# A change to a kernel

A Trainium2 kernel in raw Bass. Each change is traced through the code before it is run; then its result is given, and at the end why.

## The inputs

From the reference program:

~~~python
D_MODEL = 1024
BATCH = 1
SEQ = 512
DEPTH = 2
N_CONV_LAYERS = DEPTH // 2
N_ATTN_LAYERS = DEPTH - N_CONV_LAYERS
CONV_WIDTH = 3
HEAD_DIM = 64
N_HEADS = D_MODEL // HEAD_DIM
BRANCHES = ((128, 1), (512, 4), (2048, 16))
N_BRANCHES = len(BRANCHES)
Q_WIDTH = N_BRANCHES * N_HEADS * HEAD_DIM
D_FF = -(-8 * D_MODEL // (3 * 256)) * 256
ROPE_THETA = 10000.0
RMS_EPS = 1e-6
NEG_INF = -1e30
DEPTH_2 = 1
D_MIX = D_MODEL
N_Q_HEADS = 8
N_KV_HEADS = 2
Q_PER_KV = N_Q_HEADS // N_KV_HEADS
D_ATTN = N_Q_HEADS * HEAD_DIM
D_CONV = D_MIX - D_ATTN
CONV_WIDTH_2 = 31
WINDOW = 128
BLOCK = 128
N_BUCKETS = 32
MAX_EXACT = N_BUCKETS // 2
MAX_DISTANCE = 128
D_FF_2 = int(math.ceil(8 * D_MODEL / 3 / 256) * 256)
EPS = 1e-6
D_Q = N_Q_HEADS * HEAD_DIM
D_KV = N_KV_HEADS * HEAD_DIM
D_IN = D_Q + 2 * D_KV + 2 * D_CONV
_drawn_inputs = setup_inputs
def setup_inputs(seed=0):
    out = dict(first_inputs(seed))
    for name, value in second_inputs(seed + 1).items():
        if name != "x":
            out[name + "_2"] = value
    return out
def setup_inputs(seed=0):
    import zlib
    import numpy as np
    out = dict(_drawn_inputs(seed))
    spreads = {}
    factors = {'ffn_post_g_2': 3.055, 'conv_dw_b_2': 3.68, 'conv_ln_b_2': 7.568, 'attn_sinks_2': 8.0}
    for name, (base, spread) in spreads.items():
        noise = np.random.default_rng([zlib.crc32(name.encode()), seed]).standard_normal(out[name].shape)
        drawn = base * np.exp(spread * noise) if base else spread * noise
        out[name] = __import__('jax').numpy.asarray(drawn.astype(out[name].dtype))
    for name, factor in factors.items():
        out[name] = (out[name] * factor).astype(out[name].dtype)
    return out
~~~

## The kernel

This version passes the check below. Parts that the changes do not touch are left out, as marked.

~~~python
import itertools
import math
from contextlib import ExitStack
import numpy as np
import concourse.bass as bass
from concourse import mybir
F32 = mybir.dt.float32
F32R = mybir.dt.float32r
BF16 = mybir.dt.bfloat16
I32 = mybir.dt.int32
ACT = mybir.ActivationFunctionType
ALU = mybir.AluOpType
AX = mybir.AxisListType
P = 128
S = 512
D = 1024
KC = D // P
D_FF = 2816
FC = D_FF // P
HD = 64
# ... lines 21 to 24 left out
TAPS2 = 31
C2 = 512
CB = C2 // P
# ... lines 28 to 30 left out
UNIT = 2048
GROUP = 9
# ... lines 33 to 36 left out
CONV_OUT = CONV_IN + 12
FFN_A = CONV_OUT + 4
DOWN_A = FFN_A + FC
QKV = DOWN_A + FC // 2
ATT_OUT = QKV + 4 * GROUP
FFN_B = ATT_OUT + 4
DOWN_B = FFN_B + FC
IN2 = DOWN_B + FC // 2
# ... lines 45 to 48 left out
FFN_C = OUT2B + 2
DOWN_C = FFN_C + FC
UNITS = DOWN_C + FC // 2
# ... lines 52 to 64 left out
CDB = CDW + TAPS2 * CB
LNG = CDB + CB
LNB = LNG + CB
SINK = LNB + CB
# ... lines 69 to 74 stand in the diff
    def __init__(self, eng, sem):
        self.eng, self.sem, self.n, self.i, self.per = eng, sem, 0, None, 0
    def mark(self, ins):
        ins.then_inc(self.sem, 1)
        self.n += 1
# ... lines 80 to 82 left out
    def wait(self, back=0):
        self.eng.wait_ge(self.sem, self.value(back))
    def link(self, ins):
        self.mark(ins)
        self.wait()
# ... lines 88 to 121 left out
def program(nc, x_t, pos, w_all, par, par2, masks, ident_c, zr_c, rel, onehot, skew, out_t):
    ctx = ExitStack()
    with ctx:
        cursor = [-(-nc.sbuf_base // 32) * 32]
        def sb(name, shape, dt=F32, at=None):
            size = int(np.prod(shape[1:])) * (2 if dt == BF16 else 4)
            if at is None:
                at = cursor[0]
                cursor[0] += -(-size // 32) * 32
            assert at + size <= nc.sbuf_usable_end, (name, at + size)
            return nc.alloc_sbuf_tensor_at(name, shape, dt, offset=at)
# ... lines 133 to 135 left out
        w_raw = [sb(f"w_raw{p}", [P, UNIT]) for p in range(2)]
        w_hi = [sb(f"w_hi{p}", [P, UNIT], F32R) for p in range(2)]
        w_lo = [sb(f"w_lo{p}", [P, UNIT], F32R) for p in range(2)]
        x_hi_at = cursor[0]
        x_hi = sb("x_hi", [P, KC, S], F32R)
        x_lo = sb("x_lo", [P, KC, S], F32R)
        part = sb("part", [P, KC, S], at=x_hi_at)
        region = cursor[0]
# ... lines 144 to 149 stand in the diff
        mix_lo = sb("mix_lo", [P, KC, S], F32R, at=region + 2 * K16)
        tail = region + 3 * K16
        u1 = sb("u1", [P, 2, S + 2], at=tail)
        cg = sb("cg", [P, 2, S], at=tail + 4160)
        cv = sb("cv", [P, 2, S], at=tail + 4160 + 4096)
        o_t = sb("o_t", [P, KC, S], at=region)
# ... lines 156 to 159 left out
        v1s = [sb(f"v1s{b}", [P, 4, 2, 3 * HD], at=v_at + b * 4 * 2 * 3 * HD * 4) for b in range(3)]
# ... lines 161 to 165 left out
        u2 = sb("u2", [P, CB, S + 32], at=u2_at)
# ... lines 167 to 171 left out
        work = sb("work", [P, 6, S])
# ... lines 173 to 176 left out
        mask_b = sb("mask_b", [P, 3 * P], BF16)
        ident = sb("ident", [P, P])
        ident_b = sb("ident_b", [P, P], BF16)
# ... lines 180 to 184 left out
        ACC, TMP, RQ = 0, 3, 5
# ... lines 186 to 208 left out
        bank = [ctx.enter_context(nc.psum_tensor(f"bank{i}", [P, S], F32)) for i in range(8)]
# ... lines 210 to 212 left out
        unit_done = sem("unit_done")
# ... lines 214 to 225 left out
        y_done = sem("y_done")
        y_copied = sem("y_copied")
        ysq_done = sem("ysq_done")
        yacc_done = sem("yacc_done")
# ... lines 230 to 240 left out
        mix_ready = sem("mix_ready")
# ... lines 242 to 253 left out
        at_scores = sem("at_scores")
# ... lines 255 to 263 left out
        at_av = sem("at_av")
# ... lines 265 to 306 left out
        def parts_of(u):
            if not QKV <= u < ATT_OUT:
                return [(slice(0, UNIT), None)]
            lam = (u - QKV) % GROUP
# ... lines 311 to 315 left out
        def gain(col):
            return par_s[:, col:col + 1]
# ... lines 318 to 326 left out
        def _(sp):
            sp.dma_start(par_s[:], par).then_inc(par_loaded, 16)
            for n in range(PIECES):
                part, rows = piece(n), slice(2 * n, 2 * n + 2)
                for p in range(2):
                    sp.dma_start(w_raw[p][:, part], w_all[p][:, part]).then_inc(first_landed[n], 16)
# ... lines 333 to 339 left out
            with sp.Fori(1, UNITS // 2) as i:
                for p in range(2):
                    sp.wait_ge(w_split, 2 * i + (p - 1))
                    sp.dma_start(w_raw[p][:], w_all[2 * i + p]).then_inc(w_landed[p], 16)
            sp.wait_ge(w_split, UNITS - 2)
            sp.dma_start(w_raw[0][:], w_all[UNITS - 1]).then_inc(w_landed[0], 16)
# ... lines 346 to 350 left out
        def _(pool):
# ... lines 352 to 354 left out
            for n in range(8):
                pool.wait_ge(unit_done, CONV_IN + 4 + n)
                pool.dma_start(skew[n:n + 1], erow[n:n + 1, :].unsqueeze(1).to_broadcast([1, P, 384])).then_inc(skew_written, 16)
# ... lines 358 to 363 stand in the diff
        @block.scalar
        def _(act):
            order = SelfOrder(act, act_order)
# ... lines 367 to 379 stand in the diff
            def round_piece(u, n):
                if n == 0:
                    act.wait_ge(w_landed[u % 2], 16 * (u // 2))
                    act.wait_ge(unit_done, u - 1)
                round_parts(u, parts_of(u)[2 * n:2 * n + 2], n == 3)
            def rstd(stat, out, width, ready):
# ... lines 386 to 400 stand in the diff
                scale = 1.0 if PRE_GAIN[t] is None else gain(PRE_GAIN[t] + m)
                nc.scalar.activation(x_hi[:, m, :], h[:, m, :], ACT.Copy, scale=scale).then_inc(xhi_done, 1)
                if m >= 3:
                    act.wait_ge(xacc_done, 7 * t + m - 2)
# ... lines 405 to 411 stand in the diff
                for m in range(KC):
                    act.wait_ge(h_ready, KC * (t - 1) + m + 1)
                    pre_norm_block(t, m)
                pre_norm_rstd(t)
            def ffn(u0, ev, n, sil):
                def pair(l, i=None, first=False):
# ... lines 418 to 422 left out
                    for m in range(2):
                        act.wait_ge(fff_ready, run(i, 4, sil + l + m + 1))
                        c = l + m if i is None else 4 * i + (l + m)
                        nc.scalar.activation(ff_hi[:, c, :], work[:, 4 + m, :], ACT.Copy).then_inc(ffhi_done, 1)
                    round_unit(u0 + l + 3, i, 4)
                nc.scalar.preload_act_table(ACT.Silu)
                pair(0, first=True)
                with act.Fori(0, (FC - 2) // 4) as i:
# ... lines 431 to 440 stand in the diff
            act.wait_ge(consts_ready, 2)
            for n in range(PIECES):
                act.wait_ge(first_landed[n], 16 * 3)
                for p in range(2):
                    ins = nc.scalar.activation(w_hi[p][:, piece(n)], w_raw[p][:, piece(n)], ACT.Copy)
                    if n == PIECES - 1:
                        ins.then_inc(w_rounded, 1)
                    elif p:
# ... lines 449 to 452 left out
            for l in range(12):
                if l == 5:
# ... lines 455 to 460 stand in the diff
                        act.wait_ge(mixf_ready, b + 1)
# ... lines 462 to 469 stand in the diff
            down(DOWN_A)
            post_norm(2)
            pre_norm(2)
            def attend(group, pair, name):
                def cnt(per, n):
                    return pair_count(group, pair, per, n)
                if name[0] == "S":
                    it = int(name[1])
                    for a in range(2):
                        act.wait_ge(at_negmax, cnt(16, 2 * it + a + 1))
                        part = p_slot(it, a)[:, P if it == 0 else 0:256]
# ... lines 481 to 486 left out
                elif name == "V3":
                    for a in range(2):
                        act.wait_ge(at_av, cnt(16, 15 + a))
# ... lines 490 to 495 left out
            def move_qk(group):
                act.wait_ge(rope_done, 6 * group + 6)
                for half in range(2):
                    for j in range(4):
# ... lines 500 to 506 stand in the diff
            for g in range(1, 4):
                u0 = QKV + GROUP * g
                round_unit(u0)
                for kind, x, step in interleaved(6, 16):
                    if kind == "step":
                        attend(g - 1, x, step)
                    elif kind == "chunk" and step < 4:
# ... lines 514 to 517 left out
            def mix_hi_block(b):
                act.wait_ge(at_out, 2 * b + 3)
                nc.scalar.activation(mix_hi[:, b, :], o_t[:, b, :], ACT.Copy).then_inc(mixhi_done, 1)
# ... lines 521 to 524 left out
            for n, (pair, names) in enumerate(GROUP_STEPS):
                for name in names:
                    attend(3, pair, name)
                if n == 1:
                    round_unit(ATT_OUT + 1)
                if n == 0:
                    mix_hi_block(2)
# ... lines 532 to 537 stand in the diff
                    if m < KC - 1:
                        act.wait_ge(fill_done, m + 1)
                    else:
                        act.wait_ge(unit_done, ATT_OUT + 2)
                    nc.scalar.activation(part[:, m, :], bank[2 + m % 2][:], ACT.Copy).then_inc(fill_saved, 1)
                    if m == KC - 1:
                        round_unit(ATT_OUT + 2)
                elif n == FILL_B + 1:
# ... lines 546 to 552 stand in the diff
            down(DOWN_B)
            post_norm(4)
            pre_norm(4)
            act.wait_ge(par2_loaded, 16)
            for l in range(7):
# ... lines 558 to 563 left out
                if l == 4:
                    act.wait_ge(gated, 1)
                    nc.scalar.activation(u_hi[:], u2[:, PE_BLOCK, 0:PADDED],
                                         ACT.Copy).then_inc(uhi_done, 1)
# ... lines 568 to 576 left out
            def tile_hi(t):
                act.wait_ge(b_av, t + 1)
                nc.scalar.activation(mix_hi[:, 0:4, t * P:(t + 1) * P],
                                     bank[6][:].rearrange("p (b c) -> p b c", b=4),
                                     ACT.Copy).then_inc(mixhi_done, 1)
            exponentials(0)
            for t in range(4):
# ... lines 584 to 592 left out
                for n in range(4):
                    if n % 2 == 0:
                        act.wait_ge(b_trans, 2 * t + n // 2 + 1)
                    dst = pt2[:, n, :].rearrange("p (h k) -> p h k", h=2)[:, :, lo:256]
                    nc.scalar.activation(dst, bank[4 + n % 2][:].rearrange("p (h k) -> p h k", h=2)[:, :, lo:256],
                                         ACT.Copy).then_inc(b_ptcopy, 1)
# ... lines 599 to 603 left out
                elif t == 2:
                    act.wait_ge(unit_done, DIAG2 + 2)
# ... lines 606 to 610 left out
            nc.scalar.activation(work[:, 4, :], bank[0][:], ACT.Copy, scale=1.0 / C2).then_inc(ln_mean, 1)
            for b in range(CB):
                act.wait_ge(ln_cent, b + 1)
                nc.scalar.activation(ln_squares[:, 2 * b:2 * b + 2, :].rearrange("p a n -> p (a n)"),
                                     c2[:, b, :], ACT.Square).then_inc(ln_sq, 1)
            def save_part(n):
                act.wait_ge(part_done, n + 1)
                nc.scalar.activation(y[:, 4 + n, :], bank[2 + n % 2][:], ACT.Copy).then_inc(part_saved, 1)
            for n in range(2):
                save_part(n)
            nc.scalar.preload_act_table_set("natural_log_exp_and_others")
            act.wait_ge(ln_var, 1)
            rstd(bank[1][:], work[:, 5, :], C2, ln_r)
            for b in range(CB):
                act.wait_ge(ln_scaled, b + 1)
                nc.scalar.activation(c2[:, b, :], c2[:, b, :], ACT.Silu, bias=par2_s[:, LNB + b:LNB + b + 1],
# ... lines 627 to 632 stand in the diff
            round_unit(OUT2B)
            for m in range(4):
                if m < 3:
                    act.wait_ge(pw_done, m + 1)
                else:
# ... lines 638 to 644 stand in the diff
            down(DOWN_C)
            post_norm(6)
        @block.vector
        def _(dve):
            order = SelfOrder(dve, dve_order)
            v = nc.vector
            def rest_unit(u, i=None, per=0):
                p = u % 2
                dve.wait_ge(w_rounded, run(i, per, u + 1))
                rest_parts(u, parts_of(u), True)
            def rest_piece(u, n):
                if n == 0:
# ... lines 657 to 670 stand in the diff
                dve.wait_ge(xhi_done, KC * t + m + 1)
                hi = x_hi[:, m, :].bitcast(F32)
                if PRE_GAIN[t] is None:
                    ins = v.tensor_tensor(x_lo[:, m, :], h[:, m, :], hi, ALU.subtract)
                else:
                    ins = v.scalar_tensor_tensor(x_lo[:, m, :], h[:, m, :], gain(PRE_GAIN[t] + m), hi,
                                                 ALU.mult, ALU.subtract)
                ins.then_inc(x_ready, 1)
            def xadd(t, m):
                if m < 1:
                    return
                dve.wait_ge(xsq_done, KC * t + m + 1)
                if m > 1:
                    dve.wait_ge(xacc_done, 7 * t + m - 1)
# ... lines 685 to 696 stand in the diff
                    elif m < 4:
                        v.tensor_copy(y[:, m, :], bank[OUT2_BANK[m]][:]).then_inc(y_copied, 1)
# ... lines 699 to 716 stand in the diff
                order.wait()
                v.tensor_tensor(h[:, m, :], h[:, m, :], work[:, TMP + m % 2, :], ALU.add).then_inc(h_ready, 1)
# ... lines 719 to 735 left out
            def ffn(u0, ev, t, sil):
                def pair(l, i=None, first=False):
                    dve.wait_ge(unit_done, run(i, 4, u0 + l + 1))
# ... lines 739 to 743 left out
                    dve.wait_ge(unit_done, run(i, 4, u0 + l + 2))
# ... lines 745 to 748 left out
                    order.wait()
                    v.tensor_tensor(work[:, 4, :], work[:, 4, :], work[:, 2, :], ALU.mult).then_inc(fff_ready, 1)
                    dve.wait_ge(evac, run(i, 4, ev + l + 2))
                    v.tensor_tensor(work[:, 5, :], work[:, 5, :], work[:, 3, :], ALU.mult).then_inc(fff_ready, 1)
                    rest_unit(u0 + l + 3, i, 4)
                    for m in range(2):
                        dve.wait_ge(ffhi_done, run(i, 4, sil + l + m + 1))
                        c = l + m if i is None else 4 * i + (l + m)
                        v.tensor_tensor(ff_lo[:, c, :], work[:, 4 + m, :], ff_hi[:, c, :].bitcast(F32),
                                        ALU.subtract).then_inc(ff_ready, 1)
# ... lines 759 to 765 left out
            def down(u0):
                with dve.Fori(0, 4) as i:
# ... lines 768 to 773 stand in the diff
                    if n == PIECES - 1:
                        dve.wait_ge(w_rounded, p + 1)
                    elif p == 0:
                        dve.wait_ge(first_rounded, n + 1)
                    ins = v.tensor_tensor(w_lo[p][:, piece(n)], w_raw[p][:, piece(n)],
                                          w_hi[p][:, piece(n)].bitcast(F32), ALU.subtract)
# ... lines 780 to 790 left out
            v.tensor_copy(mask_b[:], mask_f[:]).then_inc(casts_ready, 1)
            v.tensor_copy(ident_b[:], ident[:]).then_inc(casts_ready, 1)
            dve.wait_ge(b_row, 1)
            v.tensor_scalar(erow[0:8, :], bank[2][0:8, 0:384], HD ** 0.5, None, ALU.mult).then_inc(b_rowcopied, 1)
            def rotary_angles():
                order.link(v.tensor_copy(work[:, 3, :], pos_i[:]))
                order.link(v.tensor_scalar(ang[:], work[:, 3, :], gain(INV_FREQ), None, ALU.mult))
                for n in range(2):
                    r = work[:, 4 + n, :]
                    order.link(v.tensor_scalar(turn[:], ang[:], 1.0 / (2 * math.pi), 0.25 * n, ALU.mult, ALU.add))
                    src = ang[:]
                    for part in (TWO_PI_1, TWO_PI_2, TWO_PI_3):
                        order.link(v.scalar_tensor_tensor(r, turn[:], -part, src, ALU.mult, ALU.add))
                        src = r
# ... lines 805 to 808 left out
            for l in range(12):
# ... lines 810 to 823 left out
                elif l % 3 == 1:
# ... lines 825 to 832 left out
                    order.wait()
                    for tap in range(TAPS1):
                        for m in range(2):
                            w = gain(CONVW + tap * KC + 2 * g3 + m)
                            src = u1[:, m, tap:tap + S]
                            if tap == 0:
                                ins = v.tensor_scalar(cv[:, m, :], src, w, None, ALU.mult)
                            else:
                                order.wait(1)
                                ins = v.scalar_tensor_tensor(cv[:, m, :], src, w, cv[:, m, :], ALU.mult, ALU.add)
                            order.mark(ins)
                else:
# ... lines 845 to 852 left out
                    order.wait()
                    dve.wait_ge(evac, l + 1)
                    for m in range(2):
                        v.tensor_tensor(cg[:, m, :], cg[:, m, :], cv[:, m, :], ALU.mult).then_inc(mixf_ready, 1)
                    for m in range(2):
                        c = 2 * g3 + m
                        dve.wait_ge(mixhi_done, c + 1)
                        v.tensor_tensor(mix_lo[:, c, :], cg[:, m, :], mix_hi[:, c, :].bitcast(F32),
# ... lines 861 to 867 stand in the diff
            transition(1)
            ffn(FFN_A, EV_FFN_A, 1, 0)
# ... lines 870 to 872 left out
            v.tensor_tensor(cos_t[:], cos_t[:], r_pre[:], ALU.mult)
            order.mark(v.tensor_tensor(sin_t[:], sin_t[:], r_pre[:], ALU.mult))
# ... lines 875 to 883 stand in the diff
                if group or lam:
                    dve.wait_ge(rope_done, 6 * group + lam)
                v.scalar_tensor_tensor(turned[:, 0, :], b[0][:], f, cos_t[:], ALU.mult, ALU.mult)
                return v.scalar_tensor_tensor(turned[:, 3, :], b[0][:], f, sin_t[:], ALU.mult, ALU.mult)
            def rotate_second(lam, b, group):
                br, is_k = lam // 2, lam % 2
                f = 1.0 if is_k else HD ** -0.5
                dst = [qk_next[:, 4 * br + 2 * is_k + n, :] for n in range(2)]
                if br:
                    dst = [d.rearrange("p (r n) -> p n r", r=4) for d in dst]
# ... lines 894 to 897 left out
                v.scalar_tensor_tensor(turned[:, 2, :], b[1][:], f, cos_t[:], ALU.mult, ALU.mult).then_inc(evac, 1)
                dve.wait_ge(evac, EV_QKV + EV_GROUP * group + lam + 1)
                v.tensor_tensor(dst[0], seen(0), seen(1), ALU.subtract)
                v.tensor_tensor(dst[1], seen(2), seen(3), ALU.add).then_inc(rope_done, 1)
            def take_v(br, t, src):
                src = src.rearrange("p (a c d) -> p a c d", a=2, c=2)
                col = r_col[:, (4 if br == 0 else 0) + t:(4 if br == 0 else 0) + t + 1]
                dst = v1s[br][:, t, :, :].rearrange("p a (c d) -> p a c d", c=3)[:, :, 0:3:2, :]
# ... lines 906 to 915 left out
            def attend(group, pair, name):
# ... lines 917 to 941 left out
                elif name[0] == "T":
# ... lines 943 to 945 left out
                    for a in range(2):
# ... lines 947 to 949 left out
                        if it < 4:
                            c = (256 - lo) // P
                            src = bank[4 + a][:, lo:256].rearrange("p (c i r) -> p c r i", c=c, r=4)
                            dst = pt[:, a, lo:256].rearrange("p (c r i) -> p c r i", c=c, r=4)
# ... lines 954 to 959 left out
                elif name == "FACTOR":
                    dve.wait_ge(at_c0, cnt(1, 1))
                    for j in range(4):
                        rows = slice(32 * j, 32 * j + 32)
                        dst = cm[rows, :].rearrange("p (r j a) -> p r j a", r=4, j=4)[:, :, j, :]
                        ins = v.tensor_copy(dst, c0[rows, :].rearrange("p (r a) -> p r a", r=4))
                    ins.then_inc(at_cm, 1)
                elif name == "FACTORPERM":
                    dve.wait_ge(at_perm, cnt(2, 2))
                    order.link(v.tensor_copy(c0n, bank[5][:, 0:8]))
                    for t in range(4):
                        lo = P if t == 0 else 0
                        for a in range(2):
                            dve.wait_ge(at_exp, cnt(16, 2 * t + a + 1))
                            v.tensor_scalar(p0[:, a, t, lo:256], p0[:, a, t, lo:256],
                                            c0n[:, 2 * t + a:2 * t + a + 1], None, ALU.mult).then_inc(at_scaled, 1)
                elif name == "OUT":
                    for a in range(2):
# ... lines 978 to 980 left out
                        dst = o_t[rows, blk, :].rearrange("p (n r) -> p r n", r=4)
                        v.tensor_tensor(dst, bank[6 + a][rows, :].rearrange("p (r n) -> p r n", r=4),
                                        ln_l[rows, a, :].rearrange("p (r n) -> p r n", r=4),
                                        ALU.mult).then_inc(at_out, 1)
            for lam in range(GROUP):
                if lam < 7:
                    dve.wait_ge(unit_done, QKV + lam + 1)
                if lam < 6:
# ... lines 989 to 995 stand in the diff
                    rest_unit(QKV + GROUP)
            for g in range(1, 4):
                u0 = QKV + GROUP * g
                if g > 1:
                    rest_unit(u0)
                dve.wait_ge(unit_done, u0)
                for kind, x, step in interleaved(6, 16):
# ... lines 1003 to 1007 left out
                    elif kind == "unit_end":
                        dve.wait_ge(unit_done, u0 + x + 1)
# ... lines 1010 to 1015 left out
                dve.wait_ge(unit_done, u0 + 7)
                take_v0()
                rest_unit(u0 + 8)
            rest_unit(ATT_OUT)
            dve.wait_ge(unit_done, ATT_OUT)
            def mix_lo_block(b):
                dve.wait_ge(mixhi_done, KC + b + 1)
                v.tensor_tensor(mix_lo[:, b, :], o_t[:, b, :], mix_hi[:, b, :].bitcast(F32),
                                ALU.subtract).then_inc(mix_ready, 1)
# ... lines 1025 to 1030 stand in the diff
                elif n == 2:
                    rest_unit(ATT_OUT + 1)
                elif n in (5, 7):
# ... lines 1034 to 1037 left out
                elif fill and fill[0] == 1:
# ... lines 1039 to 1041 left out
                    else:
                        dve.wait_ge(unit_done, ATT_OUT + 3)
                    dve.wait_ge(fill_saved, m + 1)
                    v.tensor_tensor(part[:, m, :], part[:, m, :], bank[2 + m % 2][:], ALU.add).then_inc(fill_added, 1)
                    if m == 1:
                        rest_unit(ATT_OUT + 3)
            for b in (6, 7):
                mix_lo_block(b)
            dve.wait_ge(fill_added, KC)
            transition(3)
# ... lines 1052 to 1058 stand in the diff
            dve.wait_ge(xr_ready, 5)
            early = [(tap, b) for tap in range(TAPS2) for b in range(2)]
            late = [(tap, 2) for tap in range(TAPS2)]
# ... lines 1062 to 1064 left out
            def conv_taps(n):
                for tap, b in [taps.pop(0) for _ in range(min(n, len(taps)))]:
                    w = par2_s[:, CDW + tap * CB + b:CDW + tap * CB + b + 1]
                    src = u2[:, b, tap:tap + S]
                    if tap == 0:
                        ins = v.tensor_scalar(c2[:, b, :], src, w, par2_s[:, CDB + b:CDB + b + 1], ALU.mult, ALU.add)
                    else:
                        order.wait(1)
                        ins = v.scalar_tensor_tensor(c2[:, b, :], src, w, c2[:, b, :], ALU.mult, ALU.add)
                    order.mark(ins)
            for l in range(7):
                dve.wait_ge(unit_done, IN2 + l + 1)
                b = banks_of(l)
                if l in (0, 2):
                    if l:
                        order.wait()
# ... lines 1081 to 1085 left out
                elif l in (4, 5):
                    order.mark(scaled(q2[:, 2 * (l - 4), :], b[0][:]))
                    scaled(q2[:, 2 * (l - 4) + 1, :], b[1][:]).then_inc(evac, 1)
                else:
                    order.mark(scaled(k2[:], b[0][:]))
# ... lines 1091 to 1096 stand in the diff
                    for m in range(2):
                        dve.wait_ge(sig_done, l + m)
                        ins = v.tensor_tensor(u2[:, l - 1 + m, TAPS2 - 1:TAPS2 - 1 + S], work[:, m, :],
                                              work[:, 4 + m, :], ALU.mult)
# ... lines 1101 to 1104 left out
                    order.wait()
                if 1 <= l < 6:
                    if l == 5:
                        dve.wait_ge(uhi_done, 1)
                        v.tensor_tensor(u_lo[:], u2[:, PE_BLOCK, 0:PADDED], u_hi[:].bitcast(F32),
                                        ALU.subtract).then_inc(ulo_done, 1)
# ... lines 1111 to 1122 left out
            def tile_lo(t):
                dve.wait_ge(mixhi_done, 2 * KC + t + 1)
                cols = slice(t * P, (t + 1) * P)
                v.tensor_tensor(mix_lo[:, 0:4, cols], bank[6][:].rearrange("p (b c) -> p b c", b=4),
                                mix_hi[:, 0:4, cols].bitcast(F32), ALU.subtract).then_inc(mix_ready, 1)
# ... lines 1128 to 1132 left out
            for t in range(4):
# ... lines 1134 to 1143 left out
                for hh in range(4):
                    v.tensor_scalar(x[:, hh, lo:256], x[:, hh, lo:256], rl2[:, hh:hh + 1], None,
                                    ALU.mult).then_inc(b_prob_dve, 1)
# ... lines 1147 to 1151 left out
                if t == 3:
                    assert not taps, len(taps)
                    order.wait()
# ... lines 1155 to 1157 left out
            for b in range(CB):
                v.tensor_tensor(c2[:, b, :], c2[:, b, :], work[:, 4, :], ALU.subtract).then_inc(ln_cent, 1)
            dve.wait_ge(ln_r, 1)
            for b in range(CB):
                dve.wait_ge(ln_cent, b + 1)
                dve.wait_ge(ln_sq, b + 1)
                v.tensor_tensor(c2[:, b, :], c2[:, b, :], work[:, 5, :], ALU.mult).then_inc(ln_scaled, 1)
            for b in range(CB):
                dve.wait_ge(zhi_done, b + 1)
                v.tensor_tensor(x_lo[:, b, :], c2[:, b, :], x_hi[:, b, :].bitcast(F32), ALU.subtract).then_inc(z_ready, 1)
            rest_unit(PW2)
            rest_unit(OUT2B)
            for m in range(4):
                dve.wait_ge(mixhi_done, 2 * KC + 4 + m + 1)
# ... lines 1172 to 1177 stand in the diff
            transition(6)
        @block.tensor
        def _(pe):
            mm = nc.tensor.matmul
            def products(out, w, hi, lo, start, stop, flip=False, **kw):
                pairs = ((w[0], hi), (w[0], lo), (w[1], hi))
                for n, (a, b) in enumerate(pairs):
                    ins = mm(out, b if flip else a, a if flip else b,
# ... lines 1186 to 1192 stand in the diff
                    ins = products(b[m][:], weights(u, k * 256 + m * P), hi[:, k, :], lo[:, k, :], k == 0, k == KC - 1)
                return ins
            def banks_of(l):
                n = 2 * ((l + 2) % 4)
                return bank[n], bank[n + 1]
            def unit(u, l, ev, i=None, per=0, hi=None, lo=None):
# ... lines 1199 to 1201 left out
                for m in range(2):
                    ins = block_of(u, m, banks_of(l), range(KC), hi, lo)
                ins.then_inc(unit_done, 1)
            def xstat(t):
                pe.wait_ge(xacc_done, 7 * (t + 1))
                mm(bank[3][:], ones[:], work[:, 0, :], start=True, stop=True).then_inc(xstat_done, 1)
            def first_units(t, u):
# ... lines 1209 to 1215 stand in the diff
                        if k // 2 < PIECES - 1:
                            pe.wait_ge(first_split, k // 2 + 1)
# ... lines 1218 to 1226 left out
                for l in range(2):
# ... lines 1228 to 1234 left out
                    ins.then_inc(unit_done, 1)
# ... lines 1236 to 1238 left out
            def ffn(t, u0, ev):
                first_units(t, u0)
                with pe.Fori(0, (FC - 2) // 4) as i:
                    for l in range(2, 6):
# ... lines 1243 to 1246 left out
                        ins.then_inc(unit_done, 1)
            def rows(u, c, hi, lo, start=False, i=None):
                pe.wait_ge(w_split, run(i, 2, u + 1))
                for kk in range(2):
                    n = 2 * c + kk if i is None else 2 * 2 * i + (2 * c + kk)
                    for m in range(KC):
                        ins = products(bank[m][:], weights(u, kk * D + m * P), hi[:, n, :], lo[:, n, :],
                                       start and kk == 0, False)
# ... lines 1255 to 1266 stand in the diff
                pe.wait_ge(yacc_done, 6 * t)
                mm(bank[0][:], ones[:], work[:, 0, :], start=True, stop=False)
                pe.wait_ge(ysq_done, KC * t)
                mm(bank[0][:], ones[:], work[:, 2, :], start=False, stop=True).then_inc(ystat_done, 1)
# ... lines 1271 to 1281 left out
            def projection(t, u0, ev, ready):
                pe.wait_ge(evac, ev)
                for c in range(4):
                    pe.wait_ge(mix_ready, ready[c])
# ... lines 1286 to 1292 left out
            mm(bank[2][0:8, 0:384], rel_s[0:33, :], onehot_s[0:33, :], start=True, stop=True).then_inc(b_row, 1)
# ... lines 1294 to 1322 left out
            def attend(group, pair, name):
                def cnt(per, n):
                    return pair_count(group, pair, per, n)
                if name[0] == "S":
# ... lines 1327 to 1336 left out
                    for n, (br, keys, cols) in enumerate(parts):
                        for a in range(2):
                            rows_ = slice(HD * a, HD * a + HD)
                            last = n == len(parts) - 1
# ... lines 1341 to 1344 left out
                elif name[0] == "T":
                    it = int(name[1])
                    k = ITEM_ORDER[it]
                    for a in range(2):
# ... lines 1349 to 1352 left out
                        src = p_slot(it, a)
# ... lines 1354 to 1699 left out
~~~

## The check

Each version is built for the chip and then run in the instruction-level simulator with its race detector on. The run must end, and the outputs must be finite and agree with the reference within bounds. A version can fail by a data race, a semaphore race, a deadlock, NaN or inf, wrong values, a read of memory that it has not written, or a refusal by the build. The simulator fills memory that was never written with NaN and refuses most reads of bytes that still belong to an earlier tile.

## Change 1, to the kernel above

~~~diff
--- before.py
+++ after.py
@@ -69,6 +69,14 @@
 P2COLS = SINK + 8
 POST_GAIN = [None, G_MIX_POST, G_FFN_POST, G_MIX_POST + KC, G_FFN_POST + KC, G2_MIX_POST, G2_FFN_POST]
 LAST_ROWS = [None, FFN_A - 1, QKV - 1, FFN_B - 1, IN2 - 1, FFN_C - 1, UNITS - 1]
+KEPT = [(), (1, 2, 3), (1, 2, 3), (), (1, 2, 3), (), (1, 2, 3, 4, 5, 6, 7)]
+Y_ORDER = [[4, 5, 6, 7, 0, 1, 2, 3] if kept else list(range(KC)) for kept in KEPT]
+def copied_count(t, i):
+    return sum(KC - len(kept) for kept in KEPT[1:t]) + i + 1
+def slot(u):
+    if u - 1 in LAST_ROWS[1:]:
+        return 2
+    return 3 if u - 2 in LAST_ROWS[1:] else u % 2
 PI_CLAMP = 3.1415925
 TWO_PI_1, TWO_PI_2, TWO_PI_3 = 6.28125, 1.9350051879882812e-3, 3.0199159819567528e-7
 class SelfOrder:
@@ -144,6 +152,9 @@
         ff_hi = sb("ff_hi", [P, FC, S], F32R)
         ff_lo = sb("ff_lo", [P, FC, S], F32R)
         cursor[0] += 2048
+        for n in range(2):
+            w_hi.append(sb(f"w_hi{2 + n}", [P, UNIT], F32R, at=region + 49152 + 16384 * n))
+            w_lo.append(sb(f"w_lo{2 + n}", [P, UNIT], F32R, at=region + 49152 + 16384 * n + 8192))
         K16 = KC * S * 4
         y = sb("y", [P, KC, S], at=region)
         mix_hi = sb("mix_hi", [P, KC, S], F32R, at=region + K16)
@@ -358,6 +369,7 @@
             pool.wait_ge(skew_written, 16 * 8)
             pool.wait_ge(unit_done, IN2)
             pool.dma_start(par2_s[:], par2).then_inc(par2_loaded, 16)
+            pool.wait_ge(unit_done, IN2 + 2)
             for n in range(8):
                 flat = skew[n].rearrange("q x -> (q x)")[127:127 + P * 383]
                 pool.dma_start(bias2[:, n, :], flat.rearrange("(q x) -> q x", x=383)[:, 0:256]).then_inc(bias_loaded, 16)
@@ -367,13 +379,16 @@
             def round_unit(u, i=None, per=0):
                 p = u % 2
                 act.wait_ge(w_landed[p], run(i, 8 * per, 16 * (u // 2)))
-                if u >= 2:
+                if u - 1 in LAST_ROWS[1:]:
+                    act.wait_ge(unit_done, u - 2)
+                elif u - 2 in LAST_ROWS[1:] or u - 3 in LAST_ROWS[1:]:
+                    act.wait_ge(unit_done, u - 3)
+                elif u >= 2:
                     act.wait_ge(unit_done, run(i, per, u - 1))
                 round_parts(u, parts_of(u), True)
             def round_parts(u, parts, last):
-                p = u % 2
                 for part, g in parts:
-                    ins = nc.scalar.activation(w_hi[p][:, part], w_raw[p][:, part], ACT.Copy,
+                    ins = nc.scalar.activation(w_hi[slot(u)][:, part], w_raw[u % 2][:, part], ACT.Copy,
                                                scale=1.0 if g is None else g)
                 if last:
                     ins.then_inc(w_rounded, 1)
@@ -386,15 +401,20 @@
                 order.link(nc.scalar.activation(out, stat, ACT.Ln, bias=eps_t[:], scale=1.0 / width))
                 nc.scalar.activation(out, out, ACT.Exp, scale=-0.5).then_inc(ready, 1)
             def post_norm(t):
-                for m in range(KC):
-                    act.wait_ge(y_copied, KC * (t - 1) + m + 1)
-                    if m >= 3:
-                        act.wait_ge(yacc_done, 6 * (t - 1) + m - 2)
-                    dst = work[:, ACC if m == 0 else 1 + m % 2, :]
-                    nc.scalar.activation(dst, y[:, m, :], ACT.Square).then_inc(ysq_done, 1)
-                if LAST_ROWS[t] + 2 < UNITS:
-                    round_unit(LAST_ROWS[t] + 2)
-                nc.scalar.preload_act_table_set("natural_log_exp_and_others")
+                for i, m in enumerate(Y_ORDER[t]):
+                    if m not in KEPT[t]:
+                        act.wait_ge(y_copied, copied_count(t, i))
+                    elif i < KC - 1:
+                        act.wait_ge(y_done, 7 * (t - 1) + i + 1)
+                    else:
+                        act.wait_ge(unit_done, LAST_ROWS[t] + 1)
+                    if i >= 3:
+                        act.wait_ge(yacc_done, 6 * (t - 1) + i - 2)
+                    dst = work[:, ACC if i == 0 else 1 + i % 2, :]
+                    nc.scalar.activation(dst, bank[m][:] if m in KEPT[t] else y[:, m, :],
+                                         ACT.Square).then_inc(ysq_done, 1)
+                    if i == 2 and t < 6:
+                        round_unit(LAST_ROWS[t] + 3)
                 act.wait_ge(ystat_done, t)
                 rstd(bank[0][:], work[:, RQ, :], D, yr_ready)
             def pre_norm_block(t, m):
@@ -405,7 +425,8 @@
                 dst = work[:, ACC if m == 0 else 1 + m % 2, :]
                 nc.scalar.activation(dst, h[:, m, :], ACT.Square).then_inc(xsq_done, 1)
             def pre_norm_rstd(t):
-                round_unit(LAST_ROWS[t] + 3 if t else 2)
+                if t == 0:
+                    round_unit(2)
                 act.wait_ge(xstat_done, t + 1)
                 rstd(bank[3][:], r_pre[:], D, xr_ready)
             def pre_norm(t):
@@ -431,10 +452,11 @@
                     pair(2, i)
                     pair(4, i)
             def down(u0):
+                nc.scalar.preload_act_table_set("natural_log_exp_and_others")
                 with act.Fori(0, 4) as i:
                     for l in range(2):
                         round_unit(u0 + l + 2, i, 2)
-                for l in (8, 9):
+                for l in (8, 9, 10):
                     if u0 + l + 2 < UNITS:
                         round_unit(u0 + l + 2)
             act.wait_ge(par_loaded, 16)
@@ -455,6 +477,7 @@
                     for n, dst in enumerate((sin_t, cos_t)):
                         act.wait_ge(angle_ready, n + 1)
                         nc.scalar.activation(dst[:], (work[:, 4, :], work[:, 5, :])[n], ACT.Sin).then_inc(trig_done, 1)
+                    nc.scalar.preload_act_table_set("natural_log_exp_and_others")
                 if l % 3 == 2:
                     for m in range(2):
                         b = 2 * (l // 3) + m
@@ -462,8 +485,11 @@
                         nc.scalar.activation(mix_hi[:, b, :], cg[:, m, :], ACT.Copy).then_inc(mixhi_done, 1)
                 if l:
                     round_unit(l + 2)
-            for l in range(3):
+            for l in range(2):
                 round_unit(CONV_OUT + l + 2)
+            act.wait_ge(mix_ready, KC)
+            for l in range(2):
+                round_unit(FFN_A + l)
             post_norm(1)
             pre_norm(1)
             ffn(FFN_A, EV_FFN_A, 0, 0)
@@ -500,7 +526,6 @@
                         at = 64 * (j % 2) + 32 * half
                         act.dma_start(qk[at:at + 32, j // 2::2, :],
                                       qk_next[32 * j:32 * j + 32, half::2, :]).then_inc(qk_moved, 16)
-            nc.scalar.preload_act_table_set("natural_log_exp_and_others")
             for lam in range(1, GROUP - 2):
                 round_unit(QKV + lam + 2)
             move_qk(0)
@@ -532,6 +557,9 @@
                     mix_hi_block(3)
                 elif n in (4, 6):
                     mix_hi_block(2 + n // 2)
+                if n == 27:
+                    act.wait_ge(at_scores, 16 * KC)
+                    round_unit(FFN_B)
                 fill = fill_of(n)
                 if fill and fill[0] == 0 and fill[2]:
                     m = fill[1]
@@ -546,7 +574,8 @@
                     round_unit(ATT_OUT + 3)
             for b in (6, 7):
                 mix_hi_block(b)
-            round_unit(FFN_B)
+            act.wait_ge(at_av, 16 * KC)
+            round_unit(FFN_B + 1)
             post_norm(3)
             pre_norm(3)
             ffn(FFN_B, EV_FFN_B, 1, FC)
@@ -627,6 +656,7 @@
                                      scale=par2_s[:, LNG + b:LNG + b + 1]).then_inc(z_done, 1)
                 act.wait_ge(z_done, b + 1)
                 nc.scalar.activation(x_hi[:, b, :], c2[:, b, :], ACT.Copy).then_inc(zhi_done, 1)
+            nc.scalar.preload_act_table_set("natural_log_exp_and_others")
             round_unit(PW2)
             for n in range(2, 4):
                 save_part(n)
@@ -638,7 +668,8 @@
                     act.wait_ge(unit_done, PW2 + 1)
                 nc.scalar.activation(mix_hi[:, 4 + m, :], bank[m][:], ACT.Copy).then_inc(mixhi_done, 1)
             round_unit(OUT2B + 1)
-            round_unit(FFN_C)
+            for l in range(2):
+                round_unit(FFN_C + l)
             post_norm(5)
             pre_norm(5)
             ffn(FFN_C, EV_FFN_C, 2, 2 * FC)
@@ -657,14 +688,13 @@
                     dve.wait_ge(w_rounded, u + 1)
                 rest_parts(u, parts_of(u)[n:n + 1], n == 7)
             def rest_parts(u, parts, last):
-                p = u % 2
+                p = slot(u)
                 for part, g in parts:
-                    hi = w_hi[p][:, part].bitcast(F32)
+                    hi, raw = w_hi[p][:, part].bitcast(F32), w_raw[u % 2][:, part]
                     if g is None:
-                        ins = v.tensor_tensor(w_lo[p][:, part], w_raw[p][:, part], hi, ALU.subtract)
+                        ins = v.tensor_tensor(w_lo[p][:, part], raw, hi, ALU.subtract)
                     else:
-                        ins = v.scalar_tensor_tensor(w_lo[p][:, part], w_raw[p][:, part], g, hi,
-                                                     ALU.mult, ALU.subtract)
+                        ins = v.scalar_tensor_tensor(w_lo[p][:, part], raw, g, hi, ALU.mult, ALU.subtract)
                 if last:
                     ins.then_inc(w_split, 1)
             def xlo(t, m):
@@ -685,12 +715,15 @@
                 v.tensor_tensor(work[:, ACC, :], work[:, ACC, :], work[:, 1 + m % 2, :], ALU.add).then_inc(xacc_done, 1)
             def post_norm(t):
                 last = LAST_ROWS[t]
-                for m in range(KC):
-                    if m < KC - 1:
-                        dve.wait_ge(y_done, 7 * (t - 1) + m + 1)
-                    else:
-                        dve.wait_ge(unit_done, last + 1)
-                    if t == 3:
+                for i, m in enumerate(Y_ORDER[t]):
+                    if m not in KEPT[t]:
+                        if i < KC - 1:
+                            dve.wait_ge(y_done, 7 * (t - 1) + i + 1)
+                        else:
+                            dve.wait_ge(unit_done, last + 1)
+                    if m in KEPT[t]:
+                        pass
+                    elif t == 3:
                         v.tensor_tensor(y[:, m, :], part[:, m, :], bank[m][:], ALU.add).then_inc(y_copied, 1)
                     elif t != 5:
                         v.tensor_copy(y[:, m, :], bank[m][:]).then_inc(y_copied, 1)
@@ -699,18 +732,18 @@
                     else:
                         dve.wait_ge(part_saved, m - 3)
                         v.tensor_tensor(y[:, m, :], y[:, m, :], bank[OUT2_BANK[m]][:], ALU.add).then_inc(y_copied, 1)
-                    if m >= 2:
-                        dve.wait_ge(ysq_done, KC * (t - 1) + m)
-                        if m > 2:
-                            dve.wait_ge(yacc_done, 6 * (t - 1) + m - 2)
-                        v.tensor_tensor(work[:, ACC, :], work[:, ACC, :], work[:, 1 + (m - 1) % 2, :],
+                    if i >= 2:
+                        dve.wait_ge(ysq_done, KC * (t - 1) + i)
+                        if i > 2:
+                            dve.wait_ge(yacc_done, 6 * (t - 1) + i - 2)
+                        v.tensor_tensor(work[:, ACC, :], work[:, ACC, :], work[:, 1 + (i - 1) % 2, :],
                                         ALU.add).then_inc(yacc_done, 1)
                 if last + 2 < UNITS:
-                    rest_unit(last + 1)
                     rest_unit(last + 2)
                 dve.wait_ge(yr_ready, t)
             def residual(t, m):
-                order.mark(v.scalar_tensor_tensor(work[:, TMP + m % 2, :], y[:, m, :], gain(POST_GAIN[t] + m),
+                src = bank[m][:] if m in KEPT[t] else y[:, m, :]
+                order.mark(v.scalar_tensor_tensor(work[:, TMP + m % 2, :], src, gain(POST_GAIN[t] + m),
                                                   work[:, RQ, :], ALU.mult, ALU.mult))
                 if t < 6 and m == 1:
                     xlo(t, 0)
@@ -768,6 +801,8 @@
                     for l in range(2):
                         rest_unit(u0 + l + 2, i, 2)
                 rest_unit(u0 + 10)
+                if u0 + 11 < UNITS:
+                    rest_unit(u0 + 11)
             dve.wait_ge(par_loaded, 16)
             for n in range(PIECES):
                 for p in range(2):
@@ -861,7 +896,7 @@
                                         ALU.subtract).then_inc(mix_ready, 1)
                 if l:
                     rest_unit(l + 2)
-            for l in range(2):
+            for l in range(3):
                 rest_unit(CONV_OUT + l + 2)
             dve.wait_ge(trig_done, 2)
             dve.wait_ge(skew_written, 16 * 8)
@@ -875,9 +910,6 @@
             dve.wait_ge(rcol_ps, 1)
             v.tensor_copy(r_col[:], bank[2][:, 0:8]).then_inc(rcol_ready, 1)
             v.memset(cm, 0.0).then_inc(at_out, 1)
-            for b in range(3):
-                order.mark(v.memset(v1s[b][:, :, :, HD:2 * HD], 1.0))
-            order.wait()
             dve.wait_ge(rcol_ready, 1)
             def rotate_first(lam, b, group):
                 f = 1.0 if lam % 2 else HD ** -0.5
@@ -989,7 +1021,11 @@
                     rotate_first(lam, banks_of(lam), 0)
                     rotate_second(lam, banks_of(lam), 0)
                 elif lam == 6:
+                    order.wait()
                     take_v0()
+                if lam == 3:
+                    for b in range(3):
+                        order.mark(v.memset(v1s[b][:, :, :, HD:2 * HD], 1.0))
                 if 1 <= lam <= GROUP - 3:
                     rest_unit(QKV + lam + 2)
                 if lam == 7:
@@ -1025,6 +1061,8 @@
             for n, (pair, names) in enumerate(GROUP_STEPS):
                 for name in names:
                     attend(3, pair, name)
+                if n == 29:
+                    rest_unit(FFN_B)
                 if n < 2:
                     mix_lo_block(2 * n)
                     mix_lo_block(2 * n + 1)
@@ -1052,7 +1090,6 @@
             ffn(FFN_B, EV_FFN_B, 3, FC)
             down(DOWN_B)
             transition(4)
-            order.mark(v.memset(u2[:, :, 0:TAPS2 - 1], 0.0))
             dve.wait_ge(par2_loaded, 16)
             order.mark(v.tensor_scalar(nsink, par2_s[:, SINK:SINK + 8], -1.0, None, ALU.mult))
             order.wait()
@@ -1091,6 +1128,8 @@
                     scaled(work[:, 0, :], b[1][:]).then_inc(evac, 1)
                 if l:
                     rest_unit(IN2 + l + 2)
+                if l == 1:
+                    order.mark(v.memset(u2[:, :, 0:TAPS2 - 1], 0.0))
                 if l in (1, 3):
                     dve.wait_ge(evac, EV_IN2 + l)
                     order.wait()
@@ -1172,6 +1211,7 @@
                 v.tensor_tensor(mix_lo[:, 4 + m, :], bank[m][:], mix_hi[:, 4 + m, :].bitcast(F32),
                                 ALU.subtract).then_inc(mix_ready, 1)
             rest_unit(OUT2B + 1)
+            rest_unit(FFN_C)
             transition(5)
             ffn(FFN_C, EV_FFN_C, 5, 2 * FC)
             down(DOWN_C)
@@ -1186,7 +1226,7 @@
                              start=start and n == 0, stop=stop and n == 2, **kw)
                 return ins
             def weights(u, at, n=P):
-                return w_hi[u % 2][:, at:at + n], w_lo[u % 2][:, at:at + n]
+                return w_hi[slot(u)][:, at:at + n], w_lo[slot(u)][:, at:at + n]
             def block_of(u, m, b, ks, hi=None, lo=None):
                 hi, lo = (x_hi, x_lo) if hi is None else (hi, lo)
                 for k in ks:
@@ -1209,7 +1249,7 @@
                 early = 5
                 if t:
                     for _ in range(WARM):
-                        mm(bank[1][:, 0:3 * P], ident_b[:], mask_b[:], start=True, stop=True)
+                        mm(bank[4][:, 0:3 * P], ident_b[:], mask_b[:], start=True, stop=True)
                     pe.wait_ge(w_split, u + 2)
                 def first_piece(k):
                     if k % 2 == 0:
@@ -1255,12 +1295,12 @@
                 ins.then_inc(unit_done, 1)
             def last_rows(t, u, c, hi, lo, banks=range(KC), fresh=False):
                 pe.wait_ge(w_split, u + 1)
-                for m in range(KC):
+                for i, m in enumerate(Y_ORDER[t]):
                     for kk in range(2):
                         n = 2 * c + kk
                         ins = products(bank[banks[m]][:], weights(u, kk * D + m * P), hi[:, n, :], lo[:, n, :],
                                        fresh and kk == 0, kk == 1)
-                    if m < KC - 1:
+                    if i < KC - 1:
                         ins.then_inc(y_done, 1)
                     else:
                         ins.then_inc(unit_done, 1)
~~~

### Trace

1. The diff in order.
 - Tables: `KEPT`, `Y_ORDER`, `copied_count`, `slot`.
 - Buffers: `w_hi[2..3]`, `w_lo[2..3]` at region+49152..81920.
 - Pool: `bias2` loads wait for `unit_done` IN2+2.
 - ACT `round_unit`: new `unit_done` thresholds and slots. `post_norm` follows `Y_ORDER`, squares kept banks from PSUM, waits `y_copied` through `copied_count`, and rounds LAST+3 at i == 2. `pre_norm_rstd` rounds only at t == 0. `down` rounds one unit more. Table preloads move.
 - ACT around CONV_OUT, attention and OUT2B: units FFN_x and FFN_x+1 are rounded early.
 - DVE: `rest_parts` by slot, `post_norm` skips copies of kept blocks, `residual` reads banks, and `rest_unit` calls move. The `v1s` memsets go to lam == 3 and the `u2` memset to l == 1.
 - PE: `weights` by slot, warm-up matmuls in bank 4, `last_rows` in `Y_ORDER`.

2. Slots. With FFN_A=16, DOWN_A=38 and QKV=49, the unit after each last one uses slot 2 and the next uses slot 3. `ff_lo` starts at region+45056 with 2048 bytes per chunk, so slot 2 covers chunks 2..9 and slot 3 chunks 10..17. Unit 49 waits `unit_done` ≥ 47, so units 0..46 are done. Unit 46 is row unit 8 and reads chunks 16 and 17. Both slots are free. Unit 50 waits 47 as well. Unit 51 uses slot 1, last used by unit 47, and waits 48. The count is exact.

3. Does `ff_lo` overwrite slots 2 and 3 while units 16 and 17 need them? Chunk 2 is first written in `pair(2)`, behind `unit_done` ≥ u0+3, so both units are finished. The first pair writes only chunks 0 and 1, below region+49152.

4. Slots against the first mixer. `u1`, `cg`, `cv` span region+49152..61504. `act.wait_ge(mix_ready, KC)` needs the eighth `mix_lo`, which follows all reads of `cg` and, through `mixf_ready`, those of `cv` and the taps. Closed.

5. Raw-buffer supply at i == 2. For t = 1 unit 18 loads once `w_split` ≥ 17, which `rest_unit(16)` gives before `transition(1)`. For t = 2 unit 51 needs 50, given by `rest_unit(u0 + 11)` = unit 49. For t = 5 `rest_unit(FFN_C)` precedes the transition. DVE does not depend on ACT having passed i == 2 to supply these.

6. The removed `order.wait()` after the `v1s` memsets also covered the `sin_t` product. `rotate_first` still sits behind `dve.wait_ge(rcol_ready, 1)`, whose increment comes from a DVE copy issued after that product. The Trainium skill describes VectorE's queue as strict FIFO and warns that the DRAIN after every op does not make a dependent read safe; here a completion semaphore of a later instruction is waited on. The same form of cover already served the unmarked `cos_t` product. The `v1s` memset at lam == 3 follows `unit_done` ≥ QKV+4, and `order.wait()` precedes `take_v0`. The `u2` memset at l == 1 follows `unit_done` ≥ IN2+2, after slots 2 and 3 were used.

7. Attention tail. FFN_B at n == 27 waits `at_scores` 128, and FFN_B+1 waits `at_av` 128. `GROUP_STEPS`, `FILL_B` and the placement of `qk` are left out, so whether n == 27 is late enough for all scores to have been issued is not decided here. At OUT2B, FFN_C waits `unit_done` ≥ FFN_C-2 = OUT2B, which follows the `z_ready` reads of `c2`. The placement of `par2_s` and `nsink` is left out.

8. PSUM. For t = 1, 2, 4 banks 1, 2, 3 stay live until `residual`. The `ystat` matmul writes bank 0, whose copy at i == 4 precedes ACT's square and PE's wait on `yacc_done`. Warm-up now uses bank 4, copied first, so it no longer writes live bank 1. `xstat` writes bank 3 after all `xacc_done` of that norm, hence after residual m = 3. Following units use banks 4..7 first. Legal reads: ACT and DVE may both read PSUM, one PSUM tensor per instruction.

9. `y_copied` counts. DVE increments once per m not in `KEPT[t]`. ACT waits `copied_count(t, i)` = earlier copies + i + 1. That form is right only when no kept block comes before position i in `Y_ORDER[t]`.
 - t = 1: blocks 4,5,6,7,0 are copied at i = 0..4, waits 1..5, increments 1..5. Right.
 - t = 2: base 5, waits 6..10. Right.
 - t = 3: base 10, waits 11..18 with eight copies.
 - t = 4: base 18, waits 19..23 with five copies.
 - t = 5: base 23, waits 24..31. For m < 4 and m ≥ 4 alike, each branch increments once.

10. t = 6. `KEPT[6]` = (1..7) and `Y_ORDER[6]` = [4, 5, 6, 7, 0, 1, 2, 3]. Blocks 4..7 at i = 0..3 are kept: ACT waits `y_done` 36..39, and DVE passes without copying. At i = 4, m = 0 is the only block not kept. ACT waits `copied_count(6, 4)`: the sum over t = 1..5 is 5 + 5 + 8 + 5 + 8 = 31, plus 4 + 1 gives 36.

11. Can anything bring `y_copied` to 36? DVE at t = 6 runs `v.tensor_copy(y[:, m, :], bank[...])` with `then_inc(y_copied, 1)` for m = 0 only. The total becomes 32. The increments of `y_copied` are in this `post_norm`, and no later transition follows t = 6. The needed value would be 32, and the wait is four higher.

12. Consequence. ACT stops before the fifth square of t = 6, so `ysq_done` stays at 8·5 + 4 = 44. DVE at i = 4 can pass its wait of 44, then at i = 5 waits 45 and stops. `yacc_done` never reaches 36, PE never issues the last statistic, `yr_ready` never reaches 6, and no final output is formed. The stop does not depend on timing.

13. Weighing. The slot reuse, moved memsets and bank reads close in steps 2 to 6 and 8, apart from the hidden placements in step 7. An earlier stop at n == 27 is possible but not shown, and would be of the same kind. The certain fault is the wait for 36 against a final count of 32 in `post_norm(6)`. The forecast is a hang at the last norm.

Verdict before the run: it deadlocks (chance of passing: 3 in 100).

### Result

The version deadlocked.

~~~text
DeadlockException: Deadlock detected!
simulate(): machine quiescent with 13 timeline(s) still parked — deadlock:
  The program has branches, so an instruction said to be still to come may never run.
  Core 0: ACT is stuck at I-1997 (EventSemaphore, just before kernel.py:414): y_copied (Sem121) is 32 and must be >= 36. Everything found on this core that adds to it has run; DVE I-5145 (TensorCopy, kernel.py:729) is the last in program order.
  Core 0: PE is stuck at I-12605 (Matmult, kernel.py:1308): yacc_done (Sem123) is 33 and must be >= 36. DVE I-5151 (TensorTensor, kernel.py:739) would add 1, but comes 1 instruction after I-5150, where DVE is stuck; 2 more instructions would add to it.
  Core 0: PL is stuck at I-12622 (EventSemaphore, just after kernel.py:375): barrier_Pool_Activation_PE_DVE_SP_gather (Sem96) is 0 and must be >= 4. SP I-12619 (Drain, just after kernel.py:359) would add 1, but comes 9 instructions after I-164, where SP is stuck; 3 more instructions would add to it.
  Core 0: SP is stuck at I-164 (DMACopy, kernel.py:359): h_ready (Sem126) is 40 and must be >= 41. DVE I-5161 (TensorTensor, kernel.py:751) would add 1, but comes 7 instructions after I-5150, where DVE is stuck; 7 more instructions would add to it.
  Core 0: DVE is stuck at I-5150 (EventSemaphore, just before kernel.py:739): ysq_done (Sem122) is 44 and must be >= 45. ACT I-1998 (Activation, kernel.py:414) would add 1, but comes 1 instruction after I-1997, where ACT is stuck; 3 more instru
~~~

## Trying a fix

Steps 9 to 12 already found it: `copied_count(6, 4)` asks `y_copied` for 36, while the ACT line of the message shows 32 with every increment run. Its `+ i + 1` also counts kept blocks 4 to 7, which DVE never copies. The DVE, PE and SP stops follow.

~~~diff
--- before.py
+++ after.py
@@ -73,5 +73,5 @@
 Y_ORDER = [[4, 5, 6, 7, 0, 1, 2, 3] if kept else list(range(KC)) for kept in KEPT]
 def copied_count(t, i):
-    return sum(KC - len(kept) for kept in KEPT[1:t]) + i + 1
+    return sum(KC - len(kept) for kept in KEPT[1:t]) + sum(m not in KEPT[t] for m in Y_ORDER[t][:i + 1])
 def slot(u):
     if u - 1 in LAST_ROWS[1:]:
~~~

The wait at t = 6 becomes 31 + 1 = 32, given by the copy of block 0. For t = 1 to 5 every value stays as it was. ACT can then square banks 0 to 3's blocks, `yacc_done` reaches 36, and bank 0 is overwritten only after its copy. What remains is a race or wrong value that the hang hid, in the last `residual` reading banks 1 to 7 or in the reused slots. Chance of passing: 85 in 100.

The patched version passed the check.

The pass confirms that the hang in the last norm is gone and that no second fault shows behind it; the patched version was not run on a chip. The patch cures the fault. `copied_count` now counts only the positions whose block is copied, so the wait keeps its full meaning. It adds no order and gives up no part of the change: `KEPT[6]` and the order of t = 6 stay. The printed lines show no other place to mend.

## Why change 1 failed

The rule comes from the code: a wait must not exceed the increments that can precede it. Before the change every norm copied all eight blocks in natural order, so the position in the loop plus one was also the number of copies in that norm, and `KC * (t - 1) + m + 1` was exact. The count does not depend on timing, so a chip would hang as well (not run).

The trace in hindsight. The forecast before the first run was right, by the real cause. Steps 9 to 11 decided it, and step 12 followed the stop on to DVE and PE as the message shows it. Step 7 rested on left-out lines (`GROUP_STEPS`, the placement of `qk`, `par2_s` and `nsink`). The result settles that n == 27 does not stop the program, since ACT reached the last norm. The patched version keeps these placements, and its pass covers the doubts for the simulator only.

To carry over. When a semaphore wait is computed from a position in a reordered list and some positions no longer increment, compute wait and increment totals for every row of the table, above all a row where a skipped position comes before one that waits.
